# A change to a kernel

A Trainium2 kernel in raw Bass. Each change is traced through the code before it is run; then its result is given, and at the end why.

## The inputs

From the reference program:

~~~python
D_MODEL = 1024
BATCH = 1
SEQ = 128
DEPTH = 2
DEC_BATCH = 1
DEC_SEQ = 512
PAST_LEN = 128
GRID_W = 64
ROPE_BASE = 10000.0
EPS = 1e-6
Q_BLOCK = 128
DA_HEADS = 4
DA_DH = 64
DA_OUT = DA_HEADS * 2 * DA_DH
MLA_HEADS = 8
MLA_Q_RANK = 256
MLA_KV_RANK = 128
MLA_NOPE = 64
MLA_ROPE = 32
MLA_V = 64
MLA_OUT = MLA_HEADS * MLA_V
SWA_HEADS = 8
SWA_KV_HEADS = 2
SWA_DH = 64
WINDOW = 128
W_BLOCK = 128
SWA_OUT = SWA_HEADS * SWA_DH
IN_SIZES = (DA_OUT, DA_OUT, DA_OUT, MLA_Q_RANK, MLA_KV_RANK, MLA_ROPE,
            SWA_HEADS * SWA_DH, SWA_KV_HEADS * SWA_DH, SWA_KV_HEADS * SWA_DH)
IN_COLS = 3 * DA_OUT + MLA_Q_RANK + MLA_KV_RANK + MLA_ROPE + SWA_HEADS * SWA_DH + 2 * SWA_KV_HEADS * SWA_DH
N_EXPERTS = 16
EXPERT_FF = 1024
CAPACITY_FACTOR = 2
kernel_name = 'hybrid_flow_prefix_diffmla_swa_ec'
~~~

The reference program's inputs, by name, type and shape:

~~~text
x_prompt: float32 [1, 128, 1024]
x_sample: float32 [1, 512, 1024]
cache_da_k: float32 [1, 2, 128, 4, 128]
cache_da_v: float32 [1, 2, 128, 4, 128]
cache_mla_ckv: float32 [1, 2, 128, 128]
cache_mla_krope: float32 [1, 2, 128, 32]
cache_swa_k: float32 [1, 2, 128, 2, 64]
cache_swa_v: float32 [1, 2, 128, 2, 64]
c: float32 [1, 1024]
c_ctx: float32 [1024]
w_ada: float32 [2, 1024, 6144]
b_ada: float32 [2, 6144]
norm1: float32 [2, 1024]
norm2: float32 [2, 1024]
w_in: float32 [2, 1024, 2720]
da_lq1: float32 [2, 64]
da_lk1: float32 [2, 64]
da_lq2: float32 [2, 64]
da_lk2: float32 [2, 64]
da_subln: float32 [2, 128]
mla_q_norm: float32 [2, 256]
mla_w_qb: float32 [2, 256, 768]
mla_kv_norm: float32 [2, 128]
mla_w_kvb: float32 [2, 128, 1024]
swa_sink: float32 [2, 8]
w_gate: float32 [2, 1024, 3072]
w_br_da: float32 [2, 512, 1024]
w_br_mla: float32 [2, 512, 1024]
w_br_swa: float32 [2, 512, 1024]
w_o: float32 [2, 1024, 1024]
w_router: float32 [2, 1024, 16]
w_ff1: float32 [2, 16, 1024, 1024]
w_ff3: float32 [2, 16, 1024, 1024]
w_ff2: float32 [2, 16, 1024, 1024]
final_norm: float32 [1024]
~~~

## The kernel

This version passes the check below. Parts that the changes do not touch are left out, as marked.

~~~python
import math
from contextlib import ExitStack
import numpy as np
import concourse.bass as bass
from concourse import mybir
FP32 = mybir.dt.float32
FP32R = mybir.dt.float32r
U32 = mybir.dt.uint32
ALU = mybir.AluOpType
ACT = mybir.ActivationFunctionType
AX = mybir.AxisListType
P = 128
D = 1024
KT = D // P
DEPTH = 2
NLAT, NPR, NCTX = 512, 128, 128
T = NLAT + NPR
TT = T // P
PRT = TT - 1
LT = NLAT // P
KEYS = NLAT + NCTX + NPR
# ... lines 22 to 26 left out
QR, KVR, MROPE, MNOPE, MV, MH = 256, 128, 32, 64, 64, 8
# ... lines 28 to 41 left out
RING = 6
HALF = 4
CHUNK = HALF * 512
def _layout(parts):
    at, out = 0, {}
    for name, width in parts:
# ... lines 48 to 56 left out
def shape_constants():
# ... lines 58 to 87 left out
    turn = np.zeros((2 * MROPE, T))
    turn[:MROPE, :NLAT], turn[MROPE:, :NLAT], turn[:MROPE, NLAT:] = np.cos(a32), np.sin(a32), 1.0
    put("turn32", slice(MNOPE, P), -(MQ ** -0.5) * turn)
    lam = np.array([[0.8 - 0.6 * math.exp(-0.3 * l) for l in range(DEPTH)]]).T
    lam = np.concatenate([lam, 1.0 - lam], axis=1).astype(np.float32)
# ... lines 93 to 96 left out
    def block(kind, c0, width=512):
# ... lines 98 to 122 left out
CHUNKS = layer_chunks()
FIRST = {}
# ... lines 125 to 128 left out
FIRST_CHUNKS = 2 * len(ADA_BLOCKS["ada_first"])
CHUNK_BASE, PAIR_BASE, _at = [], [], FIRST_CHUNKS
# ... lines 131 to 136 left out
def _turns(parts):
    at, out = 0, {}
# ... lines 139 to 146 left out
MM, _mm_dense = _turns([
    ("ada_first", 4), ("norm1", 1), ("da_v", TT), ("da_q", 4), ("da_k_rot", 12), ("da_s", 2), ("ada_x", 3),
    ("da_out", 16), ("mla_in", 10), ("kr_rot", 1), ("mla_v", KEY_TILES),
    ("mla_heads", MLA_N + 2 * MH), ("ada_y", 3), ("mla_out", 16), ("sw_kv_rot", 7),
    ("sw_s", 2), ("sw_out", 16), ("o", 8), ("norm2", 1), ("router", 1), ("ada_z", 2), ("ada_next", 4),
    ("pairs", 0)])
# ... lines 153 to 171 left out
H_TILES, H_AT = [], {}
def _h_tiles(name, turns, chunks, cols):
    H_AT[name] = len(H_TILES)
    for t_, c_, (c0, width) in zip(turns, chunks, cols):
        H_TILES.append((t_, c_, c0, width))
_four = [(m * P, P) for m in range(4)]
_h_tiles("da_q", [MM["da_q"] + m for m in range(4)], [FIRST["in"] + 2] * 4, _four)
_h_tiles("da_k", DA_K, [FIRST["in"] + 4] * 4, _four)
_h_tiles("da_gate", [MM["da_out"] + 2 * m for m in range(KT)], [FIRST["br_da"] - 2 + 3 * (m // 4) for m in range(KT)],
         _four * 2)
_h_tiles("mla_in", [MM["mla_in"] + m for m in range(4)], [FIRST["qb"] - 4] * 4,
         _four[:3] + [(3 * P - MNOPE, MQ)])
_h_tiles("sw_q", SW_Q, [FIRST["qb"] - 2] * 4, _four)
_h_tiles("mla_gate", [MM["mla_out"] + 2 * m for m in range(KT)], [FIRST["br_mla"] - 2 + 3 * (m // 4) for m in range(KT)],
         _four * 2)
# ... lines 187 to 193 stand in the diff
UK = HALF // UNITS
PAIR_UNITS = PAIR_CHUNKS * UNITS
# ... lines 196 to 223 left out
    lo = max(t - 1, 0)
# ... lines 225 to 238 left out
def build(nc, a):
    ctx = ExitStack()
    with ctx:
# ... lines 242 to 249 left out
        def rounded(name, host, at, shape):
            return nc.alloc_sbuf_tensor_at(name, shape, FP32R, offset=place[host] + 4 * at)
# ... lines 252 to 255 left out
        def sem(name):
            return ctx.enter_context(nc.semaphore(name))
        ring = [sb(f"ring{i}", [P, HALF, 512]) for i in range(RING)]
        x = sb("x", [P, KT, T])
        h = sb("h", [P, KT, T])
        merged = sb("merged", [P, KT, T])
        tok = merged[:, :, :].rearrange("p k t -> p (k t)").rearrange("p (t c) -> p t c", c=D)
        SCRATCH = 15872
        scratch = sb("scratch", [P, SCRATCH])
        pt = sb("pt", [P, 2, T])
        h_hi = rounded("h_hi", "x", 0, [P, KT, NLAT])
# ... lines 267 to 272 stand in the diff
        rows = sb("rows", [NROWS, P])
        cols = sb("cols", [P, NROWS])
        mod = sb("mod", [P, 48, 2])
# ... lines 276 to 280 left out
        lam = sb("lam", [P, 8])
# ... lines 282 to 303 left out
        da_q, da_k = view(0, 4, T), view(2560, 4, KEYS)
# ... lines 305 to 316 left out
        ml_o = view(7936, 4, T)
# ... lines 318 to 323 left out
        sw_q, sw_kraw = view(12288, 4, T), view(2560, KEYS)
# ... lines 325 to 347 left out
        mm = [ctx.enter_context(nc.psum_tensor(f"mm{i}", [P, 1024], FP32)) for i in range(2)]
        tp = ctx.enter_context(nc.psum_tensor("tp", [P, 1024], FP32))
        oo = [ctx.enter_context(nc.psum_tensor(f"oo{i}", [P, 512], FP32)) for i in range(2)]
        slot_in = [sem(f"slot{i}_in") for i in range(RING)]
        chunks_free = sem("chunks_free")
        mm_full = [sem(f"mm{i}_full") for i in range(2)]
        mm_empty = [sem(f"mm{i}_empty") for i in range(2)]
        t_full, t_empty = sem("t_full"), sem("t_empty")
# ... lines 356 to 367 left out
        new_ready, new_sent, v_sent = sem("new_ready"), sem("new_sent"), sem("v_sent")
# ... lines 369 to 373 left out
        e_ready, merged_ready = sem("e_ready"), sem("merged_ready")
# ... lines 375 to 378 left out
        sw_valued, sw_kept = sem("sw_valued"), sem("sw_kept")
        ml_exped, ml_inv_ready, ml_done = sem("ml_exped"), sem("ml_inv_ready"), sem("ml_done")
        sink_in, sink_e = sem("sink_in"), sem("sink_e")
        sw_inv_ready, sw_inv_turned, sw_r_in = sem("sw_inv_ready"), sem("sw_inv_turned"), sem("sw_r_in")
        x_ready, sum_ready = sem("x_ready"), sem("sum_ready")
# ... lines 384 to 389 stand in the diff
        pool_waited, row_now_ready = sem("pool_waited"), sem("row_now_ready")
        xhi_ready = sem("xhi_ready")
# ... lines 392 to 414 left out
        def wait_mm_full(eng, l, j, e=None):
            eng.wait_ge(mm_full[j % 2], mm_count(l, j, e))
        def wait_mm_empty(eng, l, j, e=None):
            eng.wait_ge(mm_empty[j % 2], mm_count(l, j, e))
        def wait_mm_read(eng, l, j, e=None):
            eng.wait_ge(mm_empty[j % 2], mm_count(l, j, e) + 1)
        def wait_t_full(eng, l, j, e=None):
            eng.wait_ge(t_full, t_count(l, j, e))
        def wait_t_empty(eng, l, j, e=None):
            eng.wait_ge(t_empty, t_count(l, j, e))
        def wait_t_read(eng, l, j, e=None):
            eng.wait_ge(t_empty, t_count(l, j, e) + 1)
        def wait_o_full(eng, l, j, e=None):
# ... lines 428 to 433 stand in the diff
            return (CHUNK_BASE[l] + i) // RING + 1
        def pair_slot(l, n):
# ... lines 436 to 444 left out
        def _(sp):
            sp.dma_start(const[:, :], a["const"]).then_inc(const_in, 16)
            sp.dma_start(tok[:, 0:LT, :], a["x_sample"][0].rearrange("(t p) c -> p t c", p=P)).then_inc(x_in, 16)
            sp.dma_start(tok[:, PRT, :], a["x_prompt"][0]).then_inc(x_in, 16)
# ... lines 449 to 466 left out
            for l in range(DEPTH):
# ... lines 468 to 479 left out
                for i, key in enumerate(("da_lq1", "da_lk1", "da_lq2", "da_lk2")):
                    sp.dma_start(bc[:, i * DH:(i + 1) * DH], a[key][l].partition_broadcast(P)).then_inc(small_in, 16)
                sp.dma_start(bc[:, 4 * DH:4 * DH + SW_H], a["swa_sink"][l].partition_broadcast(P)).then_inc(small_in, 16)
                sp.dma_start(bc[:, 4 * DH + SW_H:], a["lam"][l].partition_broadcast(P)).then_inc(small_in, 16)
                def load_first(of, base):
                    for n in range(FIRST_CHUNKS):
                        g = base + n
                        b, k0 = divmod(n, 2)
                        sp.wait_ge(chunks_free, g + 1)
                        sp.dma_start(ring[g % RING][:, :, :], chunk_source(of, "ada_first", k0 * HALF, b * 512, 512))\
                            .then_inc(slot_in[g % RING], 16)
                def load(i):
                    kind, k0, c0, width = CHUNKS[i]
                    sp.wait_ge(chunks_free, CHUNK_BASE[l] + i + 1)
# ... lines 494 to 498 left out
                    sp.dma_start(chunk_target(kind, slot(l, i), width),
                                 chunk_source(l, kind, k0, c0, width)).then_inc(slot_in[slot(l, i)], 16)
# ... lines 501 to 505 left out
                sp.wait_ge(layer_free, l + 1)
                sp.dma_start(da_ctx, a["cache_da_k"][0, l].rearrange("t h d -> t (h d)")).then_inc(ctx_kin, 16)
                sp.dma_start(ctx_in[:, 0:KVR], a["cache_mla_ckv"][0, l]).then_inc(ctx_kin, 16)
                sp.dma_start(ctx_in[:, KVR + MNOPE:KVR + MQ], a["cache_mla_krope"][0, l]).then_inc(ctx_kin, 16)
                sp.dma_start(ctx_in[:, 224:352], a["cache_swa_k"][0, l].rearrange("t h d -> t (h d)")).then_inc(ctx_kin, 16)
                sp.dma_start(da_v[:, LT, :], a["cache_da_v"][0, l].rearrange("t h d -> t (h d)")).then_inc(ctx_vin, 16)
                sp.dma_start(wr[:, :, :], a["w_router"][l].rearrange("(k p) e -> p k e", p=P)).then_inc(wr_in, 16)
                for i in range(0 if l == 0 else RING, FIRST["qb"] + 2):
# ... lines 514 to 520 stand in the diff
                        wait_mm_full(sp, l, MM["mla_out"] + 1)
                        sp.dma_start(sw_v[:, LT, :],
                                     a["cache_swa_v"][0, l].rearrange("t h d -> t (h d)")).then_inc(sw_vin, 16)
# ... lines 524 to 526 left out
                with sp.Fori(0, PAIRS) as e:
# ... lines 528 to 530 left out
                    for half, blocks in ((0, hidden), (1, hidden), (0, out), (1, out)):
                        for w, c0 in blocks:
                            for k0 in (0, HALF):
                                sp.wait_ge(chunks_free, e * PAIR_CHUNKS + (PAIR_BASE[l] + n + 1))
# ... lines 535 to 538 left out
            sp.wait_ge(y_ready, 2)
            sp.dma_start(a["y_sample"][0].rearrange("(t p) c -> p t c", p=P), tok[:, 0:LT, :]).then_inc(y_sent, 16)
            sp.dma_start(a["y_prompt"][0], tok[:, PRT, :]).then_inc(y_sent, 16)
            sp.wait_ge(y_sent, 32)
            sp.wait_ge(new_sent, DEPTH * NEW_STORES * 16)
            sp.wait_ge(v_sent, DEPTH * 2 * 16)
        @block.gpsimd
        def _(pool):
# ... lines 547 to 552 left out
            for l in range(DEPTH):
# ... lines 554 to 575 left out
                w_ = ring[slot(l, FIRST["qb"])][:, :, :].rearrange("p k c -> p (k c)").rearrange("p (n c) -> p n c", c=P)
# ... lines 577 to 635 left out
        def _(pe):
# ... lines 637 to 643 left out
            def product(out, lhs, rhs, terms, before=None):
                for n in range(terms):
                    if before is not None:
                        before(n)
                    for lo, hi in ((0, 512), (512, T)):
                        last = pe.matmul(out[:, lo:hi], lhs(n), rhs(n)[:, lo:hi],
                                         start=(n == 0), stop=(n == terms - 1))
                return last
            def norm_of_x(l, turn, n):
                pe.wait_ge(sum_ready, n)
                wait_mm_empty(pe, l, turn)
                for lo, hi in ((0, 512), (512, T)):
                    last = pe.matmul(mm[turn % 2][:, lo:hi], ones, tmp[2][:, lo:hi], start=True, stop=True)
                last.then_inc(mm_full[turn % 2], 1)
            def norm_sum(l, turn, sq0, used0, tiles):
                wait_mm_empty(pe, l, turn)
                for k in range(tiles):
                    pe.wait_ge(sq_ready, l * PER_LAYER["sq_ready"] + (sq0 + k + 1))
                    for lo, hi in ((0, 512), (512, T)):
                        last = pe.matmul(mm[turn % 2][:, lo:hi], ones, tmp[k % 2][:, lo:hi],
                                         start=(k == 0), stop=(k == tiles - 1))
                    last.then_inc(sq_used if k < tiles - 1 else mm_full[turn % 2], 1)
            def wait_chunks(l, i, n):
                for c in range(i, i + n):
                    pe.wait_ge(slot_in[slot(l, c)], 16 * chunk_use(l, c))
            def weight(i, k, c0, c1):
                return ring[slot(l, i + k // HALF)][:, k % HALF, c0:c1]
            def product_h(l, q, before=None):
                j, chunk, c0, width = H_TILES[q]
# ... lines 673 to 680 stand in the diff
                            before(k)
                        for i, (w_, h_) in enumerate(((dw_lo, h_hi), (dw_hi, h_lo), (dw_hi, h_hi))):
                            pe.matmul(out[0:width, 0:NLAT], w_[u % 2][:, kk, 0:width], h_[:, k, 0:NLAT],
                                      start=(k == 0 and i == 0), stop=(k == KT - 1 and i == 2))
# ... lines 685 to 703 stand in the diff
                    wait_mm_empty(pe, l, j)
                    for k in range(KT):
                        if t == 0:
                            before(k)
                        last = pe.matmul(mm[j % 2][:, 0:width], h[:, k, t * P:(t + 1) * P],
                                         weight(chunk, k, c0, c0 + width), start=(k == 0), stop=(k == KT - 1))
                    last.then_inc(mm_full[j % 2], 1)
# ... lines 711 to 718 left out
            def modulate(l, turn, base):
                wait_mm_empty(pe, l, turn)
# ... lines 721 to 726 left out
                last.then_inc(mm_full[turn % 2], 1)
# ... lines 728 to 749 left out
            for l in range(DEPTH):
# ... lines 751 to 807 left out
                for s in range(DA_N + 3):
# ... lines 809 to 818 left out
                    if s >= 3:
# ... lines 820 to 825 left out
                        for b, tile in enumerate(tiles):
# ... lines 827 to 830 left out
                for b in range(3):
                    modulate(l, MM["ada_x"] + b, CHUNK_BASE[l] + FIRST["ada_x"] + 2 * b)
                fold_blocks(l, TR["ada_x"], MM["ada_x"] + 2, [ada_row[0][:, b, :] for b in range(3)])
                def da_turned():
# ... lines 835 to 841 stand in the diff
                c = FIRST["qb"] - 4
                wait_chunks(l, c, 2)
                for m in range(4):
                    product_h(l, H_AT["mla_in"] + m)
                wait_chunks(l, c + 2, 2)
                for m in range(4):
                    product_h(l, H_AT["sw_q"] + m)
# ... lines 849 to 856 left out
                pe.matmul(mm[j % 2][MNOPE:MQ, 0:NLAT], c_("swap32", slice(MNOPE, MQ)), ml_k[0][MNOPE:MQ, 0:NLAT],
                          start=True, stop=True).then_inc(mm_full[j % 2], 1)
                pe.wait_ge(c_normed, l * 2 + 2)
                wait_t_read(pe, l, TR["mla_ctx"])
                wait_chunks(l, FIRST["qb"], 2)
# ... lines 862 to 866 left out
                for t in range(KEY_TILES):
                    j = MM["mla_v"] + t
                    wait_mm_empty(pe, l, j)
                    pe.matmul(mm[j % 2][:, 0:512], ckv[:, t * P:(t + 1) * P], wkvb[:, :, MNOPE:],
                              start=True, stop=True).then_inc(mm_full[j % 2], 1)
# ... lines 872 to 891 left out
                def mla_score(i):
# ... lines 893 to 903 left out
                    last.then_inc(mm_full[j % 2], 1)
# ... lines 905 to 930 left out
                        mla_value(mla_last(s - 3))
                for b in range(3):
# ... lines 933 to 940 stand in the diff
                    src = sw_q[:, m, 0:NLAT] if m < 4 else sw_kraw[:, 0:NLAT]
                    j = SW_ROT[m]
                    wait_mm_read(pe, l, SW_Q[m] if m < 4 else SW_K)
                    wait_mm_empty(pe, l, j)
                    pe.matmul(mm[j % 2][:, 0:NLAT], c_("swap"), src, start=True, stop=True).then_inc(mm_full[j % 2], 1)
                for q in range(2):
                    sw_rotate(2 * q)
                    sw_rotate(2 * q + 1)
                    product_h(l, H_AT["sw_kv"] + q)
# ... lines 950 to 960 left out
                for b in range(2):
                    wait_mm_empty(pe, l, MM["sw_s"] + b)
                    wait_o_empty(pe, l, OO["sw"] + b)
                    pe.sem_inc(mm_full[b], 1)
# ... lines 965 to 967 left out
                def sw_score(i):
                    t, j = divmod(i, SW_J)
                    parts, _, _, _ = sw_window(t)
# ... lines 971 to 973 left out
                    for lo, hi, at in parts:
                        for half in range(2):
                            r = slice(half * DH, (half + 1) * DH)
                            c0 = (i % 2) * 512 + at
# ... lines 978 to 991 left out
                def sw_value(i):
# ... lines 993 to 995 left out
                    if j == 0 and t > 0:
                        pe.wait_ge(sw_kept, l * TT + t)
# ... lines 998 to 1014 left out
                for s in range(SW_I + 3):
# ... lines 1016 to 1019 left out
                    if s >= 3:
                        sw_value(s - 3)
# ... lines 1022 to 1043 stand in the diff
                wait_mm_empty(pe, l, j)
                for k in range(KT):
                    pe.wait_ge(h_ready, l * 2 * KT + (KT + k + 1))
# ... lines 1047 to 1050 left out
                last.then_inc(mm_full[j % 2], 1)
# ... lines 1052 to 1130 left out
                for k in range(KT + 2):
                    if k < KT:
# ... lines 1133 to 1138 left out
                        last.then_inc(mm_full[j % 2], 1)
# ... lines 1140 to 1148 left out
        def _(act):
            def copy(out, in_, scale=1.0):
                return act.activation(out, in_, ACT.Copy, scale=scale)
# ... lines 1152 to 1156 left out
            def squares_of_x(l, sq0, used0, tile_ready):
                for k in range(KT):
                    if k >= 3:
                        act.wait_ge(sq_used, l * PER_LAYER["sq_used"] + (used0 + k - 2))
                    tile_ready(k)
                    act.activation(tmp[k % 2 if k else 2][:, :], x[:, k, :], ACT.Square).then_inc(sq_ready, 1)
# ... lines 1163 to 1167 left out
            def shifts(l, n, shift):
                for k in range(KT):
                    act.wait_ge(scaled, l * PER_LAYER["scaled"] + (n * KT + k + 1))
# ... lines 1171 to 1199 stand in the diff
            def squares_of_tiles(l):
                for k in range(KT):
# ... lines 1202 to 1208 left out
            for l in range(DEPTH):
                def rows_in(turn, row):
                    wait_mm_full(act, l, turn)
                    copy(row, mm[turn % 2][:, 0:512]).then_inc(mm_empty[turn % 2], 1)
# ... lines 1213 to 1225 left out
                copy(da_k[:, :, NLAT:T], tp[:, 0:512].rearrange("p (m t) -> p m t", m=4)).then_inc(t_empty, 1)
# ... lines 1227 to 1229 left out
                for k in range(KT):
                    copy(h_hi[:, k, :], h[:, k, 0:NLAT]).then_inc(h_hi_ready, 1)
                for t in range(TT):
                    j = MM["da_v"] + t
                    wait_mm_full(act, l, j)
                    copy(da_v[:, t if t < LT else PRT + 1, :], mm[j % 2][:, 0:512]).then_inc(mm_empty[j % 2], 1)
                for m in range(4):
# ... lines 1237 to 1239 left out
                    copy(da_q[:, m, :], mm[j % 2][:, 0:T], -(DH ** -0.5)).then_inc(mm_empty[j % 2], 1)
                for m in range(4):
                    j = DA_K[m]
                    if m < 3:
                        hi_of_tile(l, 4 + m + 1)
                    wait_mm_full(act, l, j)
                    copy(da_k[:, m, 0:NLAT], mm[j % 2][:, 0:NLAT])
                    copy(da_k[:, m, T:KEYS], mm[j % 2][:, NLAT:T]).then_inc(mm_empty[j % 2], 1)
                wait_mm_read(act, l, MM["da_v"] + TT - 1)
                act.dma_start(a["new_da_v"][0, l].rearrange("t h d -> t (h d)"), da_v[:, PRT + 1, :]).then_inc(v_sent, 16)
                wait_t_full(act, l, TR["da_new"])
                copy(new_out[:, :], tp[:, 0:512]).then_inc(t_empty, 1)
                wait_t_read(act, l, TR["da_new"])
# ... lines 1253 to 1260 stand in the diff
                        act.wait_ge(da_moved, l * 2 * DA_N + (2 * i + m + 1))
                        p_ = (da_p1[i % 3] if m == 0 else da_p2[i % 2])[:, 0:width]
# ... lines 1263 to 1266 left out
                def da_copy(i):
# ... lines 1268 to 1271 left out
                    copy(pt[:, i % 2, 0:width], tp[:, 0:width]).then_inc(da_copied, 1)
# ... lines 1273 to 1286 left out
                hi_of_tile(l, H_AT["da_gate"])
# ... lines 1288 to 1308 left out
                hi_of_tile(l, H_AT["sw_q"])
# ... lines 1310 to 1317 left out
                        hi_of_tile(l, H_AT["sw_q"] + m + 1)
# ... lines 1319 to 1335 left out
                copy(new_out[:, 0:P + MROPE], tp[:, 0:P + MROPE]).then_inc(t_empty, 1)
# ... lines 1337 to 1339 left out
                def keys_in(hd):
                    j = mla_prep(hd, 1)
                    wait_mm_full(act, l, j)
                    copy(ml_k[hd % 2][0:MNOPE, :], mm[j % 2][0:MNOPE, 0:KEYS]).then_inc(mm_empty[j % 2], 1)
# ... lines 1344 to 1351 left out
                def mla_copy(i):
# ... lines 1353 to 1355 left out
                    copy(ml_pt[u % 2][n][:, 0:width], tp[:, 0:width]).then_inc(t_empty, 1)
# ... lines 1357 to 1363 left out
                        mla_exp(s)
                wait_o_full(act, l, OO["mla"] + MLA_U - 1)
# ... lines 1366 to 1371 stand in the diff
                copy(sw_kraw[:, NLAT:T], tp[:, 0:P]).then_inc(t_empty, 1)
                j = SW_K
                hi_of_tile(l, H_AT["sw_kv"] + 1)
                wait_mm_full(act, l, j)
                copy(sw_kraw[:, 0:NLAT], mm[j % 2][:, 0:NLAT])
                copy(sw_kraw[:, T:KEYS], mm[j % 2][:, NLAT:T]).then_inc(mm_empty[j % 2], 1)
                j = SW_V
                wait_mm_full(act, l, j)
                copy(sw_vraw, mm[j % 2][:, 0:T]).then_inc(mm_empty[j % 2], 1)
                wait_t_full(act, l, TR["sw_vt"])
                copy(sw_v[:, 0:LT, :], tp[:, 0:NLAT].rearrange("p (t c) -> p t c", c=P))
                copy(sw_v[:, PRT + 1, :], tp[:, NLAT:T]).then_inc(t_empty, 1)
                wait_t_read(act, l, TR["sw_vt"])
                act.dma_start(a["new_swa_v"][0, l].rearrange("t h d -> t (h d)"), sw_v[:, PRT + 1, :]).then_inc(v_sent, 16)
                wait_t_full(act, l, TR["sw_new"])
                act.wait_ge(new_sent, l * NEW_STORES * 16 + 48)
                copy(new_out[:, 0:P], tp[:, 0:P]).then_inc(t_empty, 1)
# ... lines 1389 to 1401 left out
                def sw_copy(i):
# ... lines 1403 to 1406 left out
                    copy(sw_pt[:, i % 2, 0, 0:width], tp[:, 0:width]).then_inc(sw_copied[0], 1)
                for s in range(SW_I + 3):
# ... lines 1409 to 1412 left out
                    if s >= 6 and s % SW_J == 2:
                        t = (s - 6) // SW_J
                        act.wait_ge(sw_inv_turned, l * TT + (t + 1))
                        if t > 0:
                            act.wait_ge(sw_kept, l * TT + t)
                        copy(sw_r.rearrange("p j q -> p (j q)"), oo[1][:, :]).then_inc(sw_r_in, 1)
                    if 2 <= s < SW_I + 2:
                        sw_copy(s - 2)
                    if s < SW_I:
# ... lines 1422 to 1430 stand in the diff
                act.activation(aff[:, :, :], aff[:, :, :], ACT.Exp).then_inc(lg_e, 1)
                for t in range(TT):
                    wait_t_full(act, l, TR["h_tok"] + t)
                    copy(tok[:, t, :], tp[:, :]).then_inc(t_empty, 1)
# ... lines 1435 to 1451 left out
                def hi_of_tokens(half, of):
                    wait_t_full(act, l, TR["tokens"] + half, of)
                    v = tp[:, :].rearrange("p (k s) -> p k s", k=KT)
                    copy(x_hi[half][:, :, :], v[:, :, 0:CAP]).then_inc(xhi_ready, 1)
# ... lines 1456 to 1519 left out
        def _(dve):
            def tt(out, in0, in1, op):
                return dve.tensor_tensor(out, in0, in1, op)
# ... lines 1523 to 1526 left out
            def stt(out, in0, s, in1, op0, op1):
                return dve.scalar_tensor_tensor(out=out, in0=in0, scalar=s, in1=in1, op0=op0, op1=op1)
            groups = ((0, NLAT, 0), (NLAT, T, 1))
            def refine_rstd(l, turn, n, width, in_oo=False):
                wait_mm_full(dve, l, turn)
                if in_oo:
                    ts(tmp[2][:, 0:512], oo[0][:, :], 1.0 / width, ALU.mult, EPS, ALU.add)
                    ts(tmp[2][:, 512:T], oo[1][:, 0:P], 1.0 / width, ALU.mult, EPS, ALU.add).then_inc(var_ready, 1)
                else:
                    ts(tmp[2][:, :], mm[turn % 2][:, 0:T], 1.0 / width, ALU.mult, EPS, ALU.add).then_inc(var_ready, 1)
                dve.drain()
                dve.sem_inc(mm_empty[turn % 2], 1)
# ... lines 1539 to 1545 left out
            def add_squares(l, k, sq0):
                dve.wait_ge(sq_ready, l * PER_LAYER["sq_ready"] + (sq0 + k + 1))
                tt(tmp[2][:, :], tmp[2][:, :], tmp[k % 2][:, :], ALU.add).then_inc(sq_used, 1)
# ... lines 1549 to 1551 left out
            def scale_h(n):
                for k in range(KT):
                    for lo, hi, g in groups:
                        last = stt(h[:, k, lo:hi], x[:, k, lo:hi], gain[:, n, k, g:g + 1], rstd[:, lo:hi],
                                   ALU.mult, ALU.mult)
                    last.then_inc(scaled, 1)
            def rope(l, j, dst, rows_, cos, sin, t_):
                wait_mm_full(dve, l, j)
                tt(t_[rows_, 0:NLAT], mm[j % 2][rows_, 0:NLAT], sin, ALU.mult).then_inc(mm_empty[j % 2], 1)
# ... lines 1561 to 1596 stand in the diff
                                tp[:, :].rearrange("p (k t) -> p k t", k=KT)).then_inc(t_empty, 1)
            dve.memset(ctx_in[:, :], 0.0)
# ... lines 1599 to 1601 left out
            def gains(n, name):
                lo, hi = ROWS[name]
                for g in range(2):
                    stt(gain[:, n, :, g], mod[:, 24 * n + 8:24 * n + 16, g], 1.0, cols[:, lo:hi],
                        ALU.add, ALU.mult)
            def head(l):
# ... lines 1608 to 1610 left out
                dve.sem_inc(t_empty, 1)
# ... lines 1612 to 1637 left out
            for l in range(DEPTH):
# ... lines 1639 to 1716 left out
                lo_of_tile(l, H_AT["da_gate"])
# ... lines 1718 to 1743 left out
                lo_of_tile(l, H_AT["sw_q"] + 2)
                refine_rstd(l, MLA_NORM[1], 2, KVR)
                lo_of_tile(l, H_AT["sw_q"] + 3)
# ... lines 1747 to 1808 left out
                dve.sem_inc(ml_done, 1)
                lo_of_tile(l, H_AT["mla_gate"])
# ... lines 1811 to 1816 stand in the diff
                    rope(l, SW_ROT[m], dst, slice(0, P), c_("cos64"), c_("sin64"), tmp[m % 2])
                    if m == 1:
                        lo_of_tile(l, H_AT["sw_kv"] + 1)
# ... lines 1820 to 1828 left out
                def sw_move(i):
                    t, j = divmod(i, SW_J)
                    _, width, m0, _ = sw_window(t)
                    for half in range(2):
# ... lines 1833 to 1836 left out
                        c0 = (i % 2) * 512
# ... lines 1838 to 1841 left out
                    if j == SW_J - 1:
                        dve.drain()
                        tt(sw_sink[:, t % 2, :], sinks, sw_nm[:, t % 2, :], ALU.add).then_inc(sink_in, 1)
# ... lines 1845 to 1862 left out
                def sw_keep(t):
                    dve.wait_ge(sw_valued, l * 2 * SW_I + 2 * SW_J * (t + 1))
                    dve.wait_ge(sw_r_in, l * TT + (t + 1))
                    tt(sw_q[:, :, t * P:(t + 1) * P], oo[0][:, :].rearrange("p (j q) -> p j q", j=SW_J), sw_r,
                       ALU.mult).then_inc(sw_kept, 1)
                for s in range(SW_I + 4):
# ... lines 1869 to 1879 left out
                    if s == SW_I - 8:
                        lo_of_tile(l, H_AT["sw_gate"])
                dve.wait_ge(sw_copied[0], l * SW_I + SW_I)
                dve.drain()
                for b in range(2):
                    dve.sem_inc(o_empty[b], 1)
# ... lines 1886 to 1899 stand in the diff
                        add_squares(l, m - 1, KT + 3)
                add_squares(l, KT - 1, KT + 3)
# ... lines 1902 to 1904 left out
                e16 = slice(0, NE)
# ... lines 1906 to 1912 left out
                tt(aff[:, :, :], lg, stat[:, 0:TT].unsqueeze(2).to_broadcast([P, TT, NE]), ALU.subtract)\
                    .then_inc(t_empty, 1)
# ... lines 1915 to 1923 left out
                dve.wait_ge(v_sent, l * 32 + 32)
                wait_t_full(dve, l, TR["aff"])
                dve.tensor_copy(work_e[e16, :], tp[e16, 0:T]).then_inc(t_empty, 1)
# ... lines 1927 to 2027 left out
def kernel(**inputs):
# ... lines 2029 to 2031 left out
    table, lam = shape_constants()
# ... lines 2033 to 2045 left out
~~~

## The check

Each version is built for the chip and then run in the instruction-level simulator with its race detector on. The run must end, and the outputs must be finite and agree with the reference within bounds. A version can fail by a data race, a semaphore race, a deadlock, NaN or inf, wrong values, a read of memory that it has not written, or a refusal by the build. The simulator fills memory that was never written with NaN and refuses most reads of bytes that still belong to an earlier tile.

## Change 1, to the kernel above

~~~diff
--- before.py
+++ after.py
@@ -187,7 +187,14 @@
 _h_tiles("sw_kv", [SW_K, SW_V], [FIRST["br_swa"] - 4] * 2, _four[:2])
 _h_tiles("sw_gate", [MM["sw_out"] + 2 * m for m in range(KT)], [FIRST["br_swa"] - 2 + 3 * (m // 4) for m in range(KT)],
          _four * 2)
+_h_tiles("o", [MM["o"] + m for m in range(KT)], [FIRST["o"] + 2 * (m // 4) for m in range(KT)], _four * 2)
 H_N = len(H_TILES)
+GATES = {H_AT[name] + m for name in ("da_gate", "mla_gate", "sw_gate") for m in range(KT)}
+UNIT_OF, _at = [], 0
+for _q in range(H_N):
+    UNIT_OF.append(_at)
+    _at += 3 if _q in GATES else 2
+UNIT_N = _at
 AF0, AF1, BF0, BF1, AO, BO = range(6)
 UNITS = 2
 SPLITS = 4
@@ -267,6 +274,9 @@
         h_lo = rounded("h_lo", "h", 0, [P, KT, T])
         dw_lo = [rounded(f"dw_lo{i}", "x", KT * NLAT + i * HALF * P, [P, HALF, P]) for i in range(2)]
         dw_hi = [rounded(f"dw_hi{i}", "pt", i * HALF * P, [P, HALF, P]) for i in range(2)]
+        dw_lo_o = [rounded(f"dw_lo_o{i}", "scratch", 10240 + i * HALF * P, [P, HALF, P]) for i in range(2)]
+        o_hi, o_lo = rounded("o_hi", "scratch", 0, [P, 4, T]), rounded("o_lo", "scratch", 4 * T, [P, 4, T])
+        m_hi, m_lo = rounded("m_hi", "scratch", 8 * T, [P, KT, T]), rounded("m_lo", "merged", 0, [P, KT, T])
         tmp = [sb(f"tmp{i}", [P, T]) for i in range(3)]
         rstd = tmp_r = sb("rstd", [P, T])
         const = sb("const", [P, CONST_COLS])
@@ -384,6 +394,8 @@
         x_spilled, x_back = sem("x_spilled"), [sem(f"x_back{i}") for i in range(2)]
         h_hi_ready, h_lo_ready = sem("h_hi_ready"), sem("h_lo_ready")
         dw_hi_ready, dw_ready, dw_used = sem("dw_hi_ready"), sem("dw_ready"), sem("dw_used")
+        o_hi_ready, o_lo_ready = sem("o_hi_ready"), sem("o_lo_ready")
+        mg_ready, m_hi_ready, m_lo_ready = sem("mg_ready"), sem("m_hi_ready"), sem("m_lo_ready")
         lg_ready, lg_e, aff_ready, top_ready = sem("lg_ready"), sem("lg_e"), sem("aff_ready"), sem("top_ready")
         rows_out, slots_ready, rows_landed = sem("rows_out"), sem("slots_ready"), [sem(f"rows{i}_landed") for i in range(2)]
         zero_ready, added, row_to_ready = sem("zero_ready"), sem("added"), sem("row_to_ready")
@@ -428,6 +440,13 @@
             eng.wait_ge(o_full[j % 2], o_count(l, j, e))
         def wait_o_empty(eng, l, j, e=None):
             eng.wait_ge(o_empty[j % 2], o_count(l, j, e))
+        def unit_source(l, q, n):
+            _, chunk, c0, width = H_TILES[q]
+            return chunk + n, ring[slot(l, chunk + n)][:, :, c0:c0 + width], width
+        def unit_lo(q, u):
+            return (dw_lo_o if q >= H_AT["o"] else dw_lo)[u % 2]
+        def halves(v):
+            return v.rearrange("p (b c) -> p b c", c=512)[:, :, 0:T // 2]
         def slot(l, i):
             return (CHUNK_BASE[l] + i) % RING
         def chunk_use(l, i):
@@ -514,7 +533,7 @@
                     load(i)
                 for i in range(FIRST["qb"] + 2, N_DENSE):
                     if i == FIRST["o"] + 3:
-                        wait_mm_full(sp, l, MM["sw_out"] + 14)
+                        wait_mm_full(sp, l, MM["sw_out"] + 15)
                         for n, tiles in enumerate((slice(0, 2), slice(2, KT))):
                             sp.dma_start(x[:, tiles, :], a["x_spill"][:, tiles, :]).then_inc(x_back[n], 16)
                     if i == FIRST["br_swa"] - 4:
@@ -673,8 +692,8 @@
                 out = mm[j % 2]
                 wait_mm_empty(pe, l, j)
                 for half in range(2):
-                    u = 2 * q + half
-                    pe.wait_ge(dw_ready, l * 2 * H_N + (u + 1))
+                    u = UNIT_OF[q] + half
+                    pe.wait_ge(dw_ready, l * UNIT_N + (u + 1))
                     for kk in range(HALF):
                         k = half * HALF + kk
                         if before is not None:
@@ -685,19 +704,28 @@
                         last = pe.matmul(out[0:width, NLAT:T], weight(chunk, k, c0, c0 + width), h[:, k, NLAT:T],
                                          start=(k == 0), stop=(k == KT - 1))
                     last.then_inc(mm_full[j % 2] if half else dw_used, 1)
-            def branch_out(l, chunk, turn, o_t, turned, q0):
+            def unit_product(l, q, n, out, hi, lo, k0, terms):
+                u = UNIT_OF[q] + n
+                pe.wait_ge(dw_ready, l * UNIT_N + (u + 1))
+                for kk in range(HALF):
+                    k = k0 + kk
+                    for i, (w_, v_) in enumerate(((unit_lo(q, u), hi), (dw_hi[u % 2], lo), (dw_hi[u % 2], hi))):
+                        for b in range(2):
+                            last = pe.matmul(out[:, b * 512:b * 512 + T // 2], w_[:, kk, :],
+                                             v_[:, k, b * (T // 2):(b + 1) * (T // 2)],
+                                             start=(k == 0 and i == 0), stop=(k == terms - 1 and i == 2))
+                return last
+            def branch_out(l, chunk, turn, turned, q0):
                 for m in range(KT):
                     c = chunk + 3 * (m // 4)
                     if m % 4 == 0:
                         wait_chunks(l, c, 3)
-                    m0 = (m % 4) * P
                     j = turn + 2 * m
                     product_h(l, q0 + m)
                     if m == 0:
                         turned()
                     wait_mm_empty(pe, l, j + 1)
-                    product(mm[(j + 1) % 2], lambda k: weight(c + 2, k, m0, m0 + P), lambda k: o_t[:, k, :], 4)\
-                        .then_inc(mm_full[(j + 1) % 2], 1)
+                    unit_product(l, q0 + m, 2, mm[(j + 1) % 2], o_hi, o_lo, 0, 4).then_inc(mm_full[(j + 1) % 2], 1)
             def values(l, chunk, turn, c0, width, before):
                 for t in range(TT):
                     j = turn + t
@@ -835,7 +863,7 @@
                     for t in range(TT):
                         turn_outputs(l, TR["da"] + DA_TO[t], da_o[:, t, :], o_ready, l * TT + (t + 1))
                     wait_t_read(pe, l, TR["da"] + DA_TO[PRT])
-                branch_out(l, FIRST["br_da"] - 2, MM["da_out"], da_q, da_turned, H_AT["da_gate"])
+                branch_out(l, FIRST["br_da"] - 2, MM["da_out"], da_turned, H_AT["da_gate"])
                 wait_t_empty(pe, l, TR["mla_ctx"])
                 pe.transpose(tp[:, 0:P], ctx_in[:, 0:KVR], ident)
                 pe.transpose(tp[0:MQ, P:2 * P], ctx_in[:, KVR:KVR + MQ], ident).then_inc(t_full, 1)
@@ -933,8 +961,8 @@
                     modulate(l, MM["ada_y"] + b, CHUNK_BASE[l] + FIRST["ada_y"] + 2 * b)
                 fold_blocks(l, TR["ada_y"], MM["ada_y"] + 2, [ada_row[0][:, b, :] for b in range(3)])
                 def mla_turned():
-                    pe.wait_ge(ml_done, l + 1)
-                branch_out(l, FIRST["br_mla"] - 2, MM["mla_out"], ml_o, mla_turned, H_AT["mla_gate"])
+                    pe.wait_ge(o_lo_ready, l * 8 + 4)
+                branch_out(l, FIRST["br_mla"] - 2, MM["mla_out"], mla_turned, H_AT["mla_gate"])
                 wait_t_empty(pe, l, TR["sw_ctx"])
                 pe.transpose(tp[:, 0:P], ctx_in[:, 224:352], ident).then_inc(t_full, 1)
                 def sw_rotate(m):
@@ -1022,22 +1050,17 @@
                     if s >= 5 and s % SW_J == 1:
                         sw_turn_inverse((s - 5) // SW_J)
                 def sw_turned():
-                    pe.wait_ge(sw_kept, l * TT + TT)
-                branch_out(l, FIRST["br_swa"] - 2, MM["sw_out"], sw_q, sw_turned, H_AT["sw_gate"])
-                def merged_tile(k):
-                    if k == 0:
-                        wait_mm_read(pe, l, MM["sw_out"] + 2 * (KT - 2) + 1)
-                    if k == KT - 1:
-                        pe.wait_ge(merged_ready, l * 3 + 3)
+                    pe.wait_ge(o_lo_ready, l * 8 + 8)
+                branch_out(l, FIRST["br_swa"] - 2, MM["sw_out"], sw_turned, H_AT["sw_gate"])
                 for m in range(KT):
-                    c = FIRST["o"] + 2 * (m // 4)
-                    if m % 4 == 0:
-                        wait_chunks(l, c, 2)
+                    q = H_AT["o"] + m
                     j = MM["o"] + m
                     wait_mm_empty(pe, l, j)
-                    product(mm[j % 2], lambda k: weight(c, k, (m % 4) * P, (m % 4 + 1) * P),
-                            lambda k: merged[:, k, :], KT, merged_tile if m == 0 else None)\
-                        .then_inc(mm_full[j % 2], 1)
+                    for half in range(2):
+                        if m == 0:
+                            pe.wait_ge(m_lo_ready, l * KT + (HALF if half == 0 else KT))
+                        unit_product(l, q, half, mm[j % 2], m_hi, m_lo, half * HALF, KT)\
+                            .then_inc(mm_full[j % 2] if half else dw_used, 1)
                 norm_of_x(l, MM["norm2"], l + 2)
                 pe.wait_ge(wr_in, l * 16 + 16)
                 j = MM["router"]
@@ -1171,29 +1194,48 @@
                     act.activation(h[:, k, 0:NLAT], h[:, k, 0:NLAT], ACT.Identity, bias=mod[:, shift + k, 0:1])
                     act.activation(h[:, k, NLAT:T], h[:, k, NLAT:T], ACT.Identity, bias=mod[:, shift + k, 1:2])\
                         .then_inc(h_ready, 1)
-            def hi_of_tile(l, q):
-                _, chunk, c0, width = H_TILES[q]
-                for half in range(2):
-                    u = 2 * q + half
-                    if q > 0:
-                        if half:
+            def hi_of_units(l, q, units):
+                for n in units:
+                    u = UNIT_OF[q] + n
+                    if u >= 2:
+                        if n == 2:
+                            act.wait_ge(dw_used, l * H_N + (q + 1))
+                        elif n == 1:
+                            wait_mm_full(act, l, H_TILES[q - 1][0] + (1 if q - 1 in GATES else 0))
+                        elif q - 1 in GATES:
                             wait_mm_full(act, l, H_TILES[q - 1][0])
                         else:
                             act.wait_ge(dw_used, l * H_N + q)
-                    i = chunk + half
+                    i, w_, width = unit_source(l, q, n)
                     act.wait_ge(slot_in[slot(l, i)], 16 * chunk_use(l, i))
-                    copy(dw_hi[u % 2][:, :, 0:width], ring[slot(l, i)][:, :, c0:c0 + width]).then_inc(dw_hi_ready, 1)
+                    copy(dw_hi[u % 2][:, :, 0:width], w_).then_inc(dw_hi_ready, 1)
+            def hi_of_tile(l, q):
+                hi_of_units(l, q, range(2))
+            def hi_of_outputs(o_t):
+                for k in range(4):
+                    copy(o_hi[:, k, :], o_t[:, k, :]).then_inc(o_hi_ready, 1)
+            def hi_of_merged(l, m):
+                if m == 0:
+                    act.wait_ge(v_sent, l * 32 + 32)
+                act.wait_ge(mg_ready, l * KT + (m + 1))
+                copy(m_hi[:, m, :], merged[:, m, :]).then_inc(m_hi_ready, 1)
             def gates(l, turn, turned, q0):
+                last = q0 == H_AT["sw_gate"]
                 for m in range(KT):
                     j = turn + 2 * m
-                    if q0 + m + 1 < H_N:
-                        hi_of_tile(l, q0 + m + 1)
+                    hi_of_units(l, q0 + m, (2,))
+                    hi_of_units(l, q0 + m + 1, (0,))
                     wait_mm_full(act, l, j)
                     if m >= 2:
                         wait_mm_read(act, l, j - 3)
                     act.activation(tmp[m % 2][:, :], mm[j % 2][:, 0:T], ACT.Exp, scale=-1.0).then_inc(mm_empty[j % 2], 1)
                     if m == 0:
                         turned()
+                    if last and m > 0:
+                        hi_of_merged(l, m - 1)
+                    hi_of_units(l, q0 + m + 1, (1,))
+                if last:
+                    hi_of_merged(l, KT - 1)
             def lam_exps(l):
                 act.wait_ge(lam_e, l + 1)
                 act.activation(lam[:, 2:4], lam[:, 0:2], ACT.Exp).then_inc(lam_e_done, 1)
@@ -1253,8 +1295,8 @@
                 act.dma_start(a["new_da_k"][0, l].rearrange("t h d -> t (h d)"), new_out[:, :]).then_inc(new_sent, 16)
                 def turn_out_da(t):
                     wait_t_full(act, l, TR["da"] + DA_TO[t])
-                    copy(da_q[:, :, t * P:(t + 1) * P], tp[:, 0:512].rearrange("p (m t) -> p m t", m=4),
-                         lam[:, 7:8]).then_inc(t_empty, 1)
+                    copy(o_hi[:, :, t * P:(t + 1) * P], tp[:, 0:512].rearrange("p (m t) -> p m t", m=4),
+                         lam[:, 7:8]).then_inc(o_hi_ready, 1)
                 def da_exps(i):
                     width = T if i // DA_H < LT else P
                     for m in range(2):
@@ -1366,6 +1408,8 @@
                 hi_of_tile(l, H_AT["mla_gate"])
                 for b in range(3):
                     rows_in(MM["ada_y"] + b, ada_row[0][:, b, :])
+                act.wait_ge(ml_done, l + 1)
+                hi_of_outputs(ml_o)
                 gates(l, MM["mla_out"], lambda: None, H_AT["mla_gate"])
                 act.wait_ge(merged_ready, l * 3 + 2)
                 wait_t_full(act, l, TR["sw_ctx"])
@@ -1422,9 +1466,15 @@
                         sw_exp(s)
                     if s == SW_I - 8:
                         hi_of_tile(l, H_AT["sw_gate"])
+                act.wait_ge(sw_kept, l * TT + TT)
+                hi_of_outputs(sw_q)
                 gates(l, MM["sw_out"], lambda: None, H_AT["sw_gate"])
                 act.wait_ge(new_sent, l * NEW_STORES * 16 + NEW_STORES * 16)
-                squares_of_x(l, KT + 3, KT, lambda k: wait_mm_read(act, l, MM["o"] + k))
+                def o_tile_ready(k):
+                    if k + 1 < KT:
+                        hi_of_tile(l, H_AT["o"] + k + 1)
+                    wait_mm_read(act, l, MM["o"] + k)
+                squares_of_x(l, KT + 3, KT, o_tile_ready)
                 first_rstd(l, 3)
                 shifts(l, 1, 24)
                 act.wait_ge(lg_ready, l + 1)
@@ -1561,36 +1611,64 @@
                 tt(dst, dst, cos, ALU.mult)
                 dve.drain()
                 return tt(dst, dst, t_[rows_, 0:NLAT], ALU.add)
+            def lo_of_units(l, q, units):
+                for n in units:
+                    u = UNIT_OF[q] + n
+                    _, w_, width = unit_source(l, q, n)
+                    dve.wait_ge(dw_hi_ready, l * UNIT_N + (u + 1))
+                    tt(unit_lo(q, u)[:, :, 0:width], w_, dw_hi[u % 2][:, :, 0:width].bitcast(FP32), ALU.subtract)\
+                        .then_inc(dw_ready, 1)
             def lo_of_tile(l, q):
-                _, chunk, c0, width = H_TILES[q]
-                for half in range(2):
-                    u = 2 * q + half
-                    dve.wait_ge(dw_hi_ready, l * 2 * H_N + (u + 1))
-                    tt(dw_lo[u % 2][:, :, 0:width], ring[slot(l, chunk + half)][:, :, c0:c0 + width],
-                       dw_hi[u % 2][:, :, 0:width].bitcast(FP32), ALU.subtract).then_inc(dw_ready, 1)
+                lo_of_units(l, q, range(2))
+            def lo_of_outputs(l, which, o_t):
+                for k in range(4):
+                    dve.wait_ge(o_hi_ready, l * (TT + 8) + (TT + 4 * which + k + 1))
+                    tt(o_lo[:, k, :], o_t[:, k, :], o_hi[:, k, :].bitcast(FP32), ALU.subtract).then_inc(o_lo_ready, 1)
+            def lo_of_da_outputs(l):
+                for t in range(TT):
+                    cs = slice(t * P, (t + 1) * P)
+                    dve.wait_ge(o_hi_ready, l * (TT + 8) + (t + 1))
+                    stt(o_lo[:, :, cs], tp[:, 0:512].rearrange("p (m t) -> p m t", m=4), lam[:, 7:8],
+                        o_hi[:, :, cs].bitcast(FP32), ALU.mult, ALU.subtract).then_inc(t_empty, 1)
+            def lo_of_merged(l, m):
+                dve.wait_ge(m_hi_ready, l * KT + (m + 1))
+                tt(m_lo[:, m, :], merged[:, m, :], m_hi[:, m, :].bitcast(FP32), ALU.subtract).then_inc(m_lo_ready, 1)
             def merge(l, turn, first, q0):
+                last_branch = q0 == H_AT["sw_gate"]
                 for m in range(KT):
                     t_ = tmp[m % 2]
-                    if q0 + m + 1 < H_N:
-                        lo_of_tile(l, q0 + m + 1)
+                    th = t_[:, :].rearrange("p (b c) -> p b c", b=2)
+                    mh = merged[:, m, :].rearrange("p (b c) -> p b c", b=2)
+                    lo_of_units(l, q0 + m, (2,))
+                    lo_of_units(l, q0 + m + 1, (0,))
+                    if first and m == 0:
+                        lo_of_da_outputs(l)
                     wait_mm_read(dve, l, turn + 2 * m)
                     ts(t_[:, :], t_[:, :], 1.0, ALU.add)
                     dve.drain()
                     dve.reciprocal(t_[:, :], t_[:, :])
                     dve.drain()
+                    lo_of_units(l, q0 + m + 1, (1,))
                     j = turn + 2 * m + 1
                     wait_mm_full(dve, l, j)
+                    out = halves(mm[j % 2][:, :])
                     if first:
                         if l == 0 and m == 0:
                             dve.wait_ge(added, 16 * DEPTH * TT)
-                        tt(merged[:, m, :], mm[j % 2][:, 0:T], t_[:, :], ALU.mult)
+                        tt(mh, out, th, ALU.mult)
                     else:
-                        tt(t_[:, :], mm[j % 2][:, 0:T], t_[:, :], ALU.mult)
+                        tt(th, out, th, ALU.mult)
                         dve.drain()
                         tt(merged[:, m, :], merged[:, m, :], t_[:, :], ALU.add)
                     dve.drain()
                     dve.sem_inc(mm_empty[j % 2], 1)
+                    if last_branch:
+                        dve.sem_inc(mg_ready, 1)
+                        if m > 0:
+                            lo_of_merged(l, m - 1)
                 dve.sem_inc(merged_ready, 1)
+                if last_branch:
+                    lo_of_merged(l, KT - 1)
             for t in range(TT):
                 dve.wait_ge(t_full, t + 1)
                 dve.tensor_copy(x[:, :, t * P:(t + 1) * P],
@@ -1811,6 +1889,7 @@
                 modulation_in(TR["ada_y"], 28, 12, cols[:, b0 + 28:b0 + 40]).then_inc(t_empty, 1)
                 dve.drain()
                 gains(1, "norm2")
+                lo_of_outputs(l, 0, ml_o)
                 merge(l, MM["mla_out"], False, H_AT["mla_gate"])
                 for m in range(5):
                     dst = sw_q[:, m, 0:NLAT] if m < 4 else sw_kraw[:, 0:NLAT]
@@ -1886,14 +1965,17 @@
                 dve.sem_inc(t_empty, 1)
                 dve.drain()
                 dve.sem_inc(small_free, 1)
+                lo_of_outputs(l, 1, sw_q)
                 merge(l, MM["sw_out"], False, H_AT["sw_gate"])
                 for m in range(KT):
+                    if m + 1 < KT:
+                        lo_of_tile(l, H_AT["o"] + m + 1)
                     if m in (0, 2):
                         dve.wait_ge(x_back[m // 2], l * 16 + 16)
                     j = MM["o"] + m
                     wait_mm_full(dve, l, j)
-                    for lo, hi, g in groups:
-                        last = stt(x[:, m, lo:hi], mm[j % 2][:, lo:hi], mod[:, 16 + m, g:g + 1], x[:, m, lo:hi],
+                    for lo, hi, at, g in ((0, T // 2, 0, 0), (T // 2, NLAT, 512, 0), (NLAT, T, 512 + NLAT - T // 2, 1)):
+                        last = stt(x[:, m, lo:hi], mm[j % 2][:, at:at + hi - lo], mod[:, 16 + m, g:g + 1], x[:, m, lo:hi],
                                    ALU.mult, ALU.add)
                     last.then_inc(mm_empty[j % 2], 1)
                     if m >= 2:
~~~

### Trace

1. Hunks in order.
- Tables: `_h_tiles("o")`, `GATES`, `UNIT_OF`, `UNIT_N`. Gate tiles get three weight units, others two.
- Views: `dw_lo_o` at scratch 10240..11264, `o_hi` 0..2560, `o_lo` 2560..5120, `m_hi` 5120..10240, `m_lo` over `merged`.
- Five semaphores and the helpers `unit_source`, `unit_lo`, `halves`.
- SP: the x reload waits for `sw_out`+15 instead of +14.
- PE: `product_h` counts by `UNIT_OF`; `unit_product` serves branch outputs and `o`; turned-waits become `o_lo_ready`; `merged_tile` and the chunk waits of `o` go.
- ACT: `hi_of_units`, `hi_of_outputs`, `hi_of_merged`, a reordered `gates`, `turn_out_da` into `o_hi`, `o_tile_ready`.
- DVE: `lo_of_*`, a reordered `merge`, the `o` evacuation in three pieces.

2. Is the unit order the same on all engines? For gate q0, `hi_of_tile(q0)` emits units 0 and 1. Trip m=0 emits (q0,2), (q0+1,0), (q0+1,1). Trip 7 emits (q0+7,2), then units 0 and 1 of q0+8, which is `mla_in`, `sw_kv` or `o` tile 0. `merge` issues the same sequence and PE consumes it in that order. `UNIT_OF` numbers it 0,1,2,3..., so `l * UNIT_N + (u + 1)` matches.

3. Is each `dw_hi[u % 2]` free when overwritten?
- n=2 replaces unit 0 of the same tile. `dw_used >= l*H_N + (q+1)` follows that tile's half 0, one increment per tile.
- n=1 after a gate replaces the gate's unit 2 and waits for `H_TILES[q-1][0] + 1`. After a plain tile it replaces unit 1 and waits for that tile's turn.
- n=0 after a gate replaces unit 1 and waits for the gate's turn. After a plain tile it replaces unit 0 and waits for `dw_used >= l*H_N + q`.
`o` also increments `dw_used` once per tile, so H_N per layer holds. Each low buffer follows the matching high copy through `dw_hi_ready`, and is covered by the same waits.

4. Does a gate trip deadlock? At trip m, ACT emits (q,2) after half 0, then (q+1,0) after `mm_full(j)`, then the Exp, then (q+1,1) after `mm_full(j+1)`. The product j+1 needs (q,2), the output pieces and the bank freed by merge m-1. None needs (q+1,1). DVE asks for (q+1,1) only after `wait_mm_read(j)`, which the Exp meets. In the last branch ACT first takes `hi_of_merged(m-1)`; its `mg_ready` comes from merge m-1. DVE's `lo_of_merged(m-1)` comes after that. The loop advances at m=0, 4 and 7.

5. The DA outputs. PE transposes into `tp`. ACT copies to `o_hi` and increments `o_hi_ready`; DVE waits for it, reads the same `tp`, writes `o_lo` and increments `t_empty`. ACT and DVE therefore never read that bank together, and PE overwrites it only afterwards. The Trainium skill's PSUM page makes concurrent reads by two engines a collision; this semaphore separates them. DVE sits in `lo_of_da_outputs` before `wait_mm_read`, while ACT's path to `turned()` needs only `mm_full(j)` and earlier bank reads. Five copies, then 4 and 4, give `TT + 8`. `wait_t_read` of the last transpose covers both pieces for PE. The `stt` has one PSUM tensor input, `tp`; its second tensor is in SBUF, which is legal.

6. The MLA and SWA outputs. `ml_o` is 7936..10496, apart from `o_hi`/`o_lo` at 0..5120. ACT waits for `ml_done`, increments four times, DVE follows four times, and PE waits for `l * 8 + 4`. SWA uses `sw_q` at 12288..14848 after `sw_kept`, with `l * 8 + 8`. `sw_kraw` at 2560 lies inside `o_lo`. ACT writes it after `merged_ready, l * 3 + 2`, which follows DVE's wait on the last MLA product. That suspicion closes.

7. Can SP's `sw_v` load, released at `mla_out`+1, land in `o_hi`/`o_lo`, read until `mla_out`+15? The `sw_v` offset is left out. The new `v_sent` wait stands only before the first write of `m_hi` (5120..10240), which fits `sw_v` lying there and not below 5120. It remains a risk, not a finding. For SWA, that wait also covers the value stores before `m_hi` is written.

8. `da_k` is 2560..5632, so `o_lo` covers finished keys. `da_o`'s place is left out; it is held with `da_k` during scores, so it should not alias it.

9. `merged` in place. DVE drains, increments `mg_ready`; ACT reads tile m into `m_hi`; DVE then waits for `m_hi_ready` and writes `m_lo` over the identical elements. Input and output patterns are equal, so no shifted overlap arises. PE waits for 4 tiles, then 8, at m=0 of `o`; later trips need no more.

10. Shapes. `unit_product` writes PSUM 0..320 and 512..832, each within one bank. `halves` yields [P,2,320], and `th`/`mh` are viewed the same. The `o` pieces are 0..320 at 0, 320..512 at 512, and 512..640 at 704, ending at 832. Start fires only at k=0,i=0 in each bank; half 1 of `o` has k from 4 and accumulates. Stop fires at k=3 or k=7 with i=2.

11. The x reload. `h_hi` and gate `dw_lo` live in x. The last reader is the product of turn `sw_out`+15, and SP waits for exactly that. `unit_lo` sends `o` units to scratch, so no later write touches x. SP holds back only chunk `o`+3, and tile `o`+0 needs chunks `o`+0 and `o`+1. No cycle follows.

12. The `o` loop. ACT k=0 emits `hi(o+1)`, unit 1 after `mm_full(o)`. DVE m=0 takes it, then evacuates. At k=3 ACT waits for the first `sq_used`, given by DVE at m=2, whose `lo(o+3)` came from ACT k=2. At k=7 no next tile is asked for, and DVE m=7 asks for none. PE tile m+1 needs only these units and an empty bank. It advances.

13. PE's chunk waits for `o` are gone, but PE no longer reads the ring there. ACT waits for `slot_in`, and DVE is behind ACT. The release of `chunks_free` is left out; both ring readers precede the PE product of the chunk, so a release on that product stays sound.

14. Every printed hazard closes. The riskiest new access is `o_lo` over scratch 2560..5120 beside the SWA buffers, closed for `sw_kraw` by `merged_ready, l * 3 + 2` and only indirectly for `sw_v`. Residual risk is in unseen view offsets, as a data race. The forecast is that the version passes.

Verdict before the run: it passes the check (chance of passing: 77 in 100).

### Result

The version passed the check.

## Why change 1 passed

A near version failed with a data race:

~~~text
RaceCondition: Single-core race (core 0)
WRITE(m_hi_70) without proper synchronization with prior op READ(scratch_58) that updates v_sent to 32, but this WRITE only waited on v_sent >= 16. The prior op is SDMA packets on HWDGE queue of Activation (qActDynamicHW) engines 0,1,2,3,4,5,6,7,8,9,10,11,12,13,14,15 (#5 on engine 0).
Prior Instruction I-14688 : ACT DMACopy wait:S[t_empty]>=62 out=[dt.float32@out_new_swa_v_set:[[128, 128], [1, 128]]] in=[dt.float32@scratch_58_set+5504:[[15872, 128], [1, 128]]] queue=qActDynamicHW mode=Copy oob_is_err=True cce_op=AluOpType.bypass single_packet=False ant_dge_precooked=True  update:S[v_sent]+=16
[cut]
~~~

From that version to this one:

~~~diff
--- before.py
+++ after.py
@@ -1216,4 +1216,6 @@
                     copy(o_hi[:, k, :], o_t[:, k, :]).then_inc(o_hi_ready, 1)
             def hi_of_merged(l, m):
+                if m == 0:
+                    act.wait_ge(v_sent, l * 32 + 32)
                 act.wait_ge(mg_ready, l * KT + (m + 1))
                 copy(m_hi[:, m, :], merged[:, m, :]).then_inc(m_hi_ready, 1)
~~~

The easiest place to break was the aliasing of `m_hi` onto scratch 5120..10240. Its first tile takes 5120..5760. The message puts the source of the `new_swa_v` store at scratch element 5504, so 5504..5632 is read by a DMA that ACT issued earlier.

The near version lacked only the two lines at the head of `hi_of_merged`. There the `m_hi` write had waited on `v_sent` only up to 16, while this store raises it to 32. ACT's program order covers the issue of the store, not its reads. The Trainium skill's DMA page says that only the full completion count shows that a transfer is done.

Each layer has two such stores, of `da_v` and `sw_v`, 16 each. So `act.wait_ge(v_sent, l * 32 + 32)` covers both before tile 0. Later tiles follow on the same engine. The existing `dve.wait_ge(v_sent, l * 32 + 32)` stands later, before `work_e`, on another engine, and could not protect this write.

The rule comes from the message and the skill page: a compute instruction may rewrite a buffer only after the completion of the DMA that reads it. The checker run shows the race; the chip case is not run.

The trace in hindsight. The forecast was right; step 7 decided it by naming the `v_sent` wait ahead of `m_hi`.

Step 7 is false in "lying there and not below 5120". The store reads tile `PRT + 1` = 5 at 5504, so with 128-wide tiles `sw_v` likely starts at 4864, and tiles 0 and 1 lie inside `o_lo`. The cached tile `LT` = 4 falls at 5376..5504, above `o_lo`, so its early load is harmless. Tiles 0 and 1 are written after `act.wait_ge(merged_ready, l * 3 + 2)`.

Step 11 is false in "holds back only chunk `o`+3": SP issues in order, so every later load waits as well; there is still no cycle.

Steps 7, 8 and 13 rested on left-out lines. The pass settles those doubts for the checker.

To carry over. When a new view aliases scratch that an earlier DMA reads as its source, check that the first write waits for that DMA's full completion count, even when the same engine issued the DMA.
